# A change to a kernel

A Trainium2 kernel in raw Bass. Each change is traced through the code before it is run; then its result is given, and at the end why.

## The inputs

From the reference program:

~~~python
D_MODEL = 1024
BATCH = 1
SEQ = 256
DEPTH = 2
HEAD_DIM = 64
MOBA_HEADS = 8
MOBA_BLOCK = 256
MOBA_TOPK = 3
SB_HEADS = 8
MLA_HEADS = 8
MLA_Q_LORA = 256
MLA_KV_LORA = 128
MLA_NOPE = 64
MLA_ROPE = 32
MLA_V = 64
MLA_QK = MLA_NOPE + MLA_ROPE
ROPE_THETA = 500000.0
PARTIAL_ROT = HEAD_DIM // 4
Q_BLOCK = 128
D_FF = 2816
N_BRANCH = 3
BRANCH_W = 512
N_SUB = 3
EPS = 1e-6
MOBA_W = MOBA_HEADS * HEAD_DIM
SB_W = SB_HEADS * HEAD_DIM
SPLIT_1 = 3 * MOBA_W
SPLIT_2 = SPLIT_1 + 3 * SB_W
SPLIT_3 = SPLIT_2 + MLA_Q_LORA
SPLIT_4 = SPLIT_3 + MLA_KV_LORA
SPLIT_5 = SPLIT_4 + MLA_ROPE
N_IN = SPLIT_5 + N_BRANCH * D_MODEL
ROPE_THETA_2 = 10000.0
NORM_EPS = 1e-6
BIG = 1e9
NSA_HEADS = 8
NSA_KV_GROUPS = 2
NSA_HEADS_PER_GROUP = NSA_HEADS // NSA_KV_GROUPS
CMP_BLOCK = 32
CMP_STRIDE = 16
CMP_HIDDEN = 256
SLC_BLOCK = 64
SLC_TOPK = 16
WINDOW = 512
NSA_WIDTH = NSA_HEADS * HEAD_DIM
NSA_KV_WIDTH = NSA_KV_GROUPS * HEAD_DIM
DIFF_HEADS = 4
DIFF_QK_WIDTH = DIFF_HEADS * 2 * HEAD_DIM
def setup_inputs(seed=0):
    out = dict(first_inputs(seed))
    for name, value in second_inputs(seed + 1).items():
        if name != "x":
            out[name + "_2"] = value
    return out
def setup_inputs(seed=0):
    import zlib
    import numpy as np
    out = dict(_drawn_inputs(seed))
    spreads = {}
    factors = {'mla_q_norm': 4.281,
     'cmp_pos_k_2': 25.289,
     'cmp_k_w2_2': 2.675,
     'cmp_pos_v_2': 5.178,
     'diff_lq1_2': 4.712,
     'diff_lk1_2': 8.0,
     'diff_lq2_2': 3.483,
     'diff_lk2_2': 8.0,
     'diff_subln_2': 4.208,
     'sgu_norm_2': 8.0,
     'b_merge_2': 8.0,
     'sgu_b_2': 3.443,
     'ffn_norm_2': 2.92}
    for name, (base, spread) in spreads.items():
        noise = np.random.default_rng([zlib.crc32(name.encode()), seed]).standard_normal(out[name].shape)
        drawn = base * np.exp(spread * noise) if base else spread * noise
        out[name] = __import__('jax').numpy.asarray(drawn.astype(out[name].dtype))
    for name, factor in factors.items():
        out[name] = (out[name] * factor).astype(out[name].dtype)
    return out
~~~

## The kernel

This version passes the check below. Parts that the changes do not touch are left out, as marked.

~~~python
import math
from collections import Counter
from contextlib import ExitStack, contextmanager
import numpy as np
import concourse.bass as bass
from concourse import mybir
F32 = mybir.dt.float32
F32R = mybir.dt.float32r
I32 = mybir.dt.int32
ALU = mybir.AluOpType
ACT = mybir.ActivationFunctionType
AX = mybir.AxisListType
P = 128
S = 256
D = 1024
KD = D // P
DEPTH = 2
# ... lines 18 to 21 left out
TW = 2048
RING = 3
# ... lines 24 to 26 left out
MLA_QK = MLA_NOPE + MLA_ROPE
C_CMP, N_CMP = 32, (S - 32) // 16 + 1
# ... lines 29 to 66 left out
LAYER1 = {
    "a_ready": 22, "ada_full0": 36, "ada_full1": 36, "ada_used": 72, "arg_ready": 8, "e_ready": 16, "fills":
    37, "g_chunks": 22, "gates": 12, "gt_ready": 2, "gu_free": 22, "gb_ready": 22, "ga_ready": 22, "ub_ready": 22, "ua_ready": 22, "h_ready": 27, "hh_ready": 27, "hi_ready":
    105, "kr_ready": 1, "l_ready": 8, "lo_ready": 105, "m_free": 6, "merges": 6, "mh_ready": 2, "ml_ready": 2,
# ... lines 71 to 77 stand in the diff
    "ct_ready": 1, "cx_ready": 1, "e_ready": 24, "fills": 32, "g_chunks": 11, "gates": 12, "gh_pre": 1,
    "gh_ready": 1, "gl_ready": 1, "gu_free": 11, "gb_ready": 11, "ga_ready": 11, "ub_ready": 11, "ua_ready": 11, "h_ready": 16, "hh_ready": 16, "hi_ready": 75, "hx_ready": 2,
    "lam_exp": 1, "lam_pre": 1, "lo_ready": 75, "m_free": 6, "merges": 6, "mh_ready": 2, "mix_done": 1,
# ... lines 81 to 87 stand in the diff
            "raw_full2": 2, "sil_ready": 2, "tile_used": 6}
ADA_BESIDE_1 = {"ada_used": 6, "ada_full0": 3, "ada_full1": 3}
# ... lines 90 to 99 left out
    def counts(self, name):
        self.n[name] += 1
        return self.sems[name], UNIT.get(name, 1)
    def next(self, name, k=1):
        self.n[name] += k
        return self.sems[name], self.value(name, self.n[name])
# ... lines 106 to 110 left out
        before = Counter(self.n)
# ... lines 112 to 120 left out
def build(nc, w, ada, xin, cin, posin, const_in, block1_in, par1_in, block2_in, norms2_in, out):
    ctx = ExitStack()
    with ctx:
# ... lines 124 to 126 left out
        whi = sb("whi", [RING, TW], F32R)
        wlo = sb("wlo", [RING, TW], F32R)
        x = sb("x", [KD, S])
        hx = sb("hx", [2, KD, S], F32R)
        hhi, hlo = hx[:, 0, :, :], hx[:, 1, :, :]
# ... lines 132 to 144 left out
        rstd = sb("rstd", [2, S])
# ... lines 146 to 168 left out
        ps = ctx.enter_context(nc.psum_tensor("ps", [P, 8, 512], F32))
        def c(name, rows=P):
            a, b = CONSTS[name]
            return const[0:rows, a:b]
# ... lines 173 to 181 left out
        sq = set_a[:, 0:8, :]
        tmp = set_a[:, 8:16, :]
        ident = c("ident")
        acc = ps[:, 0:4, :].rearrange("p b (c s) -> p (b c) s", c=2)
# ... lines 186 to 192 stand in the diff
                 "yhi_ready", "y_ready",
                 "z_ready", "zm_ready", "l_ready", "sp_ready", "r_ready", "arg_ready", "w_ready",
# ... lines 195 to 275 left out
        def _(sp):
# ... lines 277 to 291 left out
            sp.dma_start(out, tmp).then_inc(s_out, 16)
            sp.wait_ge(s_out, 16)
        @block.tensor
        def _(pe):
            T = Tally(pe, sems)
            mm = nc.tensor.matmul
            free6 = [None]
            fresh_h = [False]
            def blocks(out_ap, pairs, start=True, stop=True, skip=False):
                last = None
                for i, (sh, sl, mh, ml) in enumerate(pairs):
                    first, end = i == 0, i == len(pairs) - 1
                    mm(out_ap, sh, mh, start=start and first, stop=False, skip_group_check=skip)
                    mm(out_ap, sh, ml, start=False, stop=False, skip_group_check=skip)
                    last = mm(out_ap, sl, mh, start=False, stop=stop and end, skip_group_check=skip)
                return last
# ... lines 308 to 311 left out
            def wait_bank6():
                if free6[0]:
                    pe.wait_ge(*T.nth(*free6[0]))
            def open_fill():
                k = T.n["fills"]
                T.n["fills"] += 1
                if k >= 2:
# ... lines 319 to 333 stand in the diff
                                    hhi[:, k, :], hlo[:, k, :]) for k in range(nk)])
                return last
            def tokens(bank, slot):
                for t in range(2):
                    last = blocks(ps[:, bank, t * S:(t + 1) * S],
                                  [(hhi[:, k, t * P:(t + 1) * P], hlo[:, k, t * P:(t + 1) * P],
                                    whi[:, slot, k * S:(k + 1) * S], wlo[:, slot, k * S:(k + 1) * S])
                                   for k in range(KD)])
                return last
            def project(kind):
                slot = tile()
                bank = open_fill()
# ... lines 346 to 356 stand in the diff
            def rotate(perm, src, out_ap):
# ... lines 358 to 361 left out
                mm(out_ap, perm, src, start=True, stop=True).then_inc(*T.counts("rot_ready"))
# ... lines 363 to 367 left out
            def scores(ins, u):
                k = T.n["s_ready"]
                if u >= 2:
                    pe.wait_ge(*T.nth("sm_ready", k - 1))
# ... lines 372 to 375 left out
            def turn(ins, u):
# ... lines 377 to 385 left out
                last.then_inc(*T.counts("t_ready"))
            def weigh(ins, u, before=None):
                per = ins.pair_units
                if u % per == 0:
                    k = T.n["pairs"]
                    T.n["pairs"] += 1
                    if k >= 1:
                        pe.wait_ge(*T.nth("y_ready", k))
# ... lines 394 to 421 left out
            def sticks(beside):
                for s in range(HEADS + 3):
# ... lines 424 to 443 left out
                    if s >= 3:
                        u = s - 3
                        if u % 2 == 0:
                            k = T.n["pairs"]
                            T.n["pairs"] += 1
                            if k >= 1:
                                pe.wait_ge(*T.nth("y_ready", k))
                        pe.wait_ge(*T.next("w_ready"))
# ... lines 452 to 459 left out
            def merge_branch(n):
# ... lines 461 to 470 left out
                last.then_inc(*T.counts("tile_used"))
                free6[0] = ("m_free", T.n["merges"])
            def wait_pairs():
                pe.wait_ge(*T.nth("y_ready", T.n["pairs"]))
            def output_projection():
                for i in range(4):
                    slot = tile()
                    for j in range(2):
                        for half in range(2):
                            if i == j == 0:
                                pe.wait_ge(*T.next("ml_ready"))
                            last = blocks(acc[:, 2 * i + j, :],
                                          [(whi[:, slot, k * 256 + j * P:k * 256 + (j + 1) * P],
                                            wlo[:, slot, k * 256 + j * P:k * 256 + (j + 1) * P],
# ... lines 485 to 501 stand in the diff
                T.n["g_chunks"] += 1
                for bank, summed in ((4, "ga_ready"), (6, "ua_ready")):
# ... lines 504 to 506 left out
                    features_wide(bank, slot).then_inc(*T.counts("tile_used"))
            def down(parity, first=False, end=False):
                slot = tile()
                pe.wait_ge(*T.next("a_ready"))
                for m in range(KD):
                    last = blocks(acc[:, m, :],
                                  [(whi[:, slot, cc * D + m * P:cc * D + (m + 1) * P],
# ... lines 514 to 520 stand in the diff
                down(0, first=True)
                with T.loop((NJ - 3) // 2, FFN_BODY):
                    for parity in (1, 0):
                        gate_up()
                        down(parity)
                gate_up()
                down(1)
                down(0, end=True)
            pe.wait_ge(s_const, 16)
            pe.wait_ge(s_blk1, 32)
            mean()
# ... lines 532 to 538 stand in the diff
                for i in range(4):
                    project("features")
# ... lines 541 to 549 left out
                def beside_moba(s):
# ... lines 551 to 556 left out
                    elif s == 7:
                        slot = tile()
                        features(open_fill(), slot, width=128, chunks=1).then_inc(*T.counts("tile_used"))
# ... lines 560 to 563 left out
                def beside_sticks(s):
                    if s == 0:
                        slot = tile()
                        bank = open_fill()
                        blocks(ps[0:96, bank, 0:S], [(whi[:, slot, k * 96:(k + 1) * 96],
                                                      wlo[:, slot, k * 96:(k + 1) * 96],
                                                      hhi[:, k, :], hlo[:, k, :]) for k in range(KD)])\
                            .then_inc(*T.counts("tile_used"))
                        wait_bank6()
                        pe.wait_ge(*T.next("sq_ready", 2))
                        mm(stat[:, 0, :], c1("inv256"), sq[:, 0, :], start=True, stop=False)
                        mm(stat[:, 0, :], c1("inv256"), sq[:, 1, :], start=False, stop=True)
                        mm(stat[:, 1, :], c1("inv128"), sq[:, 2, :], start=True, stop=True)\
                            .then_inc(*T.counts("stat_ready"))
                        free6[0] = None
                    elif s == 1:
                        slot = tile()
                        wait_h(3)
                        for i in range(4):
                            bank = open_fill()
                            for j in range(2):
                                col = (2 * i + j) * MLA_QK
# ... lines 586 to 590 left out
                            last.then_inc(*T.counts("tile_used" if i == 3 else "part_ready"))
                        pe.wait_ge(*T.nth("pj_out", T.n["fills"] - 4))
                        rotate(c1("perm_mla")[64:96, 64:128], kr, ps[64:128, 6, 0:S])
                    elif s == 2:
                        slot = tile()
                        for i in range(4):
                            bank = open_fill()
                            for j in range(2):
                                col = (2 * i + j) * P
# ... lines 600 to 603 left out
                        for t in range(2):
# ... lines 605 to 610 left out
                            last.then_inc(*T.counts("tile_used" if t == 1 else "part_ready"))
# ... lines 612 to 635 left out
                for half in range(2):
                    merge_gate()
                    merge_gate()
                    if half == 0:
# ... lines 640 to 652 stand in the diff
                pe.wait_ge(s_blk2, layer * 16 + 16)
                free6[0] = None
# ... lines 655 to 661 left out
                for i in range(2):
                    slot = tile()
                    features(open_fill(), slot, chunks=1).then_inc(*T.counts("part_ready"))
                    tokens(open_fill(), slot).then_inc(*T.counts("tile_used"))
# ... lines 666 to 668 left out
                features(open_fill(), slot, width=128, chunks=1).then_inc(*T.counts("tile_used"))
# ... lines 670 to 677 left out
                for kind in range(2):
                    pe.wait_ge(*T.next("xb_ready"))
                    bank = open_fill()
                    for i in range(2):
# ... lines 682 to 687 left out
                        last.then_inc(*T.counts("tile_used"))
# ... lines 689 to 709 left out
                for h in range(HEADS):
                    a = HD * (h % 2)
                    for t in range(2):
                        col = (h - h % 2 + t) * N_CMP
# ... lines 714 to 761 left out
                for i in range(2):
                    pe.wait_ge(*T.next("sq_ready"))
                    if i:
                        pe.wait_ge(*T.nth("rstd_ready", T.n["stat_ready"]))
                    for j in range(2):
                        last = mm(stat[:, j, :], c2("inv128"), sq_od[:, 2 * i + j, :], start=True, stop=True)
                    last.then_inc(*T.counts("stat_ready"))
# ... lines 769 to 778 left out
                for n in (1, 2):
                    for half in range(2):
                        merge_gate()
                        merge_gate()
                        if n == 2 and half == 0:
# ... lines 784 to 795 stand in the diff
            A = nc.scalar.activation
            def split_high():
# ... lines 798 to 800 left out
                if k - (RING - 1) >= 1:
                    act.wait_ge(*T.nth("tile_used", k - (RING - 1)))
                A(whi[:, slot, :], raw[:, slot, :], ACT.Copy).then_inc(*T.counts("hi_ready"))
            def split_ahead():
                if T.n["hi_ready"] < T.n["tile_used"] + RING:
                    split_high()
            def tile_done(wait=True):
                split_ahead()
                if wait:
                    act.wait_ge(*T.next("tile_used"))
                else:
                    T.n["tile_used"] += 1
            def last_tile_done(more, wait):
                if more is None:
                    split_ahead()
                else:
                    with act.If(more):
                        split_ahead()
                tile_done(wait)
# ... lines 820 to 825 left out
            def squares(src, n, ready, dst=None):
                for j in range(n // 2):
                    if ready:
                        act.wait_ge(*T.next(ready))
                    A((sq if dst is None else dst)[:, 2 * j:2 * j + 2, :], src[:, 2 * j:2 * j + 2, :], ACT.Square)\
                        .then_inc(*T.counts("sq_ready"))
# ... lines 832 to 925 left out
            def merged_part(half):
                act.wait_ge(*T.nth("m_free", T.n["gates"] // 2 - 1 + half))
                A(hhi[:, 4 * half:4 * half + 4, :], merged[:, 4 * half:4 * half + 4, :], ACT.Copy, scale=0.5)\
                    .then_inc(*T.counts("mh_ready"))
            def last_merge():
                for half in range(2):
                    for k in range(3):
                        if half == 1 and k == 2:
# ... lines 934 to 943 stand in the diff
                        act.wait_ge(*T.nth("gu_free", T.n["sil_ready"]))
                    A(gate_sum, ps[:, 4:6, S:2 * S], ACT.Copy).then_inc(*T.counts("gb_ready"))
                    split_ahead()
                    act.wait_ge(*T.next("ga_ready"))
                    A(gate_sum, gate_sum, ACT.Silu).then_inc(*T.counts("sil_ready"))
                    act.wait_ge(*T.next("tile_used"))
                    A(up_sum, ps[:, 6:8, S:2 * S], ACT.Copy).then_inc(*T.counts("ub_ready"))
                gate_up()
                gate_up()
                tile_done(False)
                with T.loop((NJ - 3) // 2, FFN_BODY):
                    for _ in range(2):
                        gate_up()
                        tile_done(False)
# ... lines 958 to 964 stand in the diff
                act.dma_start(first_ada[i], ada[i]).then_inc(s_first[i // 4], 16)
# ... lines 966 to 971 left out
            squares(x, KD, "x_ready")
            root()
            split_high()
# ... lines 975 to 982 stand in the diff
                high_parts(1)
# ... lines 984 to 1002 left out
                def beside_sticks(s):
                    if s == 0:
                        A(sq[:, 0:2, :], cq_raw[:, 0:2, :], ACT.Square).then_inc(*T.counts("sq_ready"))
                        A(sq[:, 2, :], cq_raw[:, 2, :], ACT.Square).then_inc(*T.counts("sq_ready"))
# ... lines 1007 to 1009 left out
                        for i in range(3):
                            act.wait_ge(*T.next("t2_ready"))
                            A(smallhi[:, i * S:(i + 1) * S], set_a[:, 4 + i, :], ACT.Copy)\
                                .then_inc(*T.counts("hh_ready"))
# ... lines 1014 to 1034 left out
                        merge_step(s % 3, 1, s // 3)
                use_exp_tanh()
# ... lines 1037 to 1050 stand in the diff
            with T.loop(DEPTH, LAYER2) as layer:
                high_parts()
                act.wait_ge(s_blk2, layer * 16 + 16)
# ... lines 1054 to 1124 left out
                act.wait_ge(*T.next("y_ready", 8))
# ... lines 1126 to 1144 left out
                for half in range(2):
                    for k in range(3):
                        merge_step(k, 1, half)
                    if half == 0:
                        act.wait_ge(*T.next("gh_pre"))
# ... lines 1150 to 1160 stand in the diff
        def _(v):
            T = Tally(v, sems)
            tt, ts, stt = nc.vector.tensor_tensor, nc.vector.tensor_scalar, nc.vector.scalar_tensor_tensor
            def over(ap, n, axis=1):
                shape = list(ap.shape)
                shape.insert(axis, n)
                return ap.unsqueeze(axis).broadcast_to(shape)
            def apart():
                nc.vector.memset(spare[:, :], 0.0)
                v.drain()
            def split_low():
                slot = T.n["lo_ready"] % RING
                v.wait_ge(*T.next("hi_ready"))
                tt(wlo[:, slot, :], raw[:, slot, :], whi[:, slot, :].bitcast(F32), ALU.subtract)\
                    .then_inc(*T.counts("lo_ready"))
            def tile_done(wait=True):
                if T.n["lo_ready"] < T.n["tile_used"] + RING:
                    split_low()
                if wait:
                    v.wait_ge(*T.next("tile_used"))
                else:
                    T.n["tile_used"] += 1
            def last_tile_done(more, wait):
                if more is None:
                    split_low()
                else:
                    apart()
                    with v.If(more):
                        split_low()
                tile_done(wait)
            def ada_unit(out_ap):
                slot = T.n["ada_used"] % 2
                v.wait_ge(*T.next(f"ada_full{slot}"))
                nc.vector.tensor_tensor_reduce(adat[:, slot, :], adat[:, slot, :], cact[:, :], 1.0, 0.0,
                                               ALU.mult, ALU.add, out_ap).then_inc(*T.counts("ada_used"))
            def shift_scale(s):
                v.drain()
                tt(modf[:, s, 0:16], modc[:, s, 0:16], p1("ada_b", 24 * s, 16), ALU.add)
                v.drain()
                stt(out=modf[:, s, 8:16], in0=modf[:, s, 8:16], scalar=1.0, in1=p1("norm_pre", 8 * s, 8),
                    op0=ALU.add, op1=ALU.mult)
                v.drain()
            def gate_of(s, weight):
                v.drain()
                tt(modf[:, s, 16:24], modc[:, s, 16:24], p1("ada_b", 24 * s + 16, 8), ALU.add)
                v.drain()
                stt(out=modf[:, s, 16:24], in0=modf[:, s, 16:24], scalar=1.0, in1=p1("norm_post", 8 * s, 8),
                    op0=ALU.add, op1=ALU.mult)
                if weight != 1.0:
# ... lines 1210 to 1220 stand in the diff
                root()
                for i in range(KD + 1):
                    if i < KD:
                        stt(out=tmp[:, i, :], in0=x[:, i, :], scalar=gain[:, i:i + 1], in1=rstd[:, 0, :],
                            op0=ALU.mult, op1=ALU.mult).then_inc(*T.counts("t2_ready"))
                    m = i - 1
                    if m < 0:
                        continue
                    v.wait_ge(*T.next("hh_ready"))
                    if shift is None:
                        last = tt(hlo[:, m, :], tmp[:, m, :], hhi[:, m, :].bitcast(F32), ALU.subtract)
                    else:
                        last = stt(out=hlo[:, m, :], in0=tmp[:, m, :], scalar=shift[:, m:m + 1],
# ... lines 1234 to 1255 stand in the diff
                tt(scratch, rot, sin, ALU.mult)
                v.drain()
                tt(dst, dst, scratch, ALU.add).then_inc(*T.counts("rope_done"))
                v.drain()
            rot6 = ps[:, 6, :].rearrange("p (c s) -> p c s", c=2)
            def masks(ins, u, e0):
# ... lines 1262 to 1269 left out
                last.then_inc(*T.counts("sm_ready"))
# ... lines 1271 to 1289 left out
            def pair_low(n, pair):
                v.wait_ge(*T.next("yhi_ready"))
                tt(ylo[:, n % 2, pair, :], ps[:, 3, 0:S],
                   yhi[:, n % 2, pair, :].bitcast(F32), ALU.subtract).then_inc(*T.counts("y_ready"))
# ... lines 1294 to 1309 left out
            def sticks(n, beside):
                w0 = T.n["w_ready"]
                for s in range(HEADS + 3):
# ... lines 1313 to 1324 left out
                    if 1 <= s <= HEADS:
                        u = s - 1
                        v.wait_ge(*T.next("l_ready"))
                        stt(out=bufB[:, u % 2, :], in0=bufA[:, u % 2, :], scalar=0.0, in1=bufB[:, u % 2, :],
                            op0=ALU.max, op1=ALU.add).then_inc(*T.counts("sp_ready"))
# ... lines 1330 to 1334 left out
            def merge_step(k, n, half, later=False):
# ... lines 1336 to 1348 left out
                else:
                    stt(out=gs[:, :, :], in0=gs[:, :, :], scalar=1.0, in1=branch, op0=ALU.add, op1=ALU.mult)
                    v.drain()
                    tt(m, m, gs[:, :, :], ALU.add).then_inc(*T.counts("m_free"))
# ... lines 1353 to 1361 left out
            def last_merge(beside=lambda half: None):
                for half in range(2):
# ... lines 1364 to 1367 left out
                    if half == 0:
# ... lines 1369 to 1380 stand in the diff
                    if ada_units == 3:
                        ada_unit(adac[:, i:i + 1])
                def ada(step, turn=None, count=ada_units):
                    def units():
                        for i in range(2 if ada_units == 3 else 0, count):
# ... lines 1386 to 1400 left out
                def gate_up():
# ... lines 1402 to 1404 left out
                    tt(gate_sum, gate_sum, ps[:, 4:6, 0:S], ALU.add).then_inc(*T.counts("ga_ready"))
# ... lines 1406 to 1408 left out
                    tt(up_sum, up_sum, ps[:, 6:8, 0:S], ALU.add).then_inc(*T.counts("ua_ready"))
                    v.drain()
                    v.wait_ge(*T.next("sil_ready"))
                    tt(a32, gate_sum, up_sum, ALU.mult).then_inc(*T.counts("gu_free"))
# ... lines 1413 to 1425 left out
                extra = {3: ADA_BESIDE_1, 2: ADA_BESIDE_2, 0: {}}[ada_units]
# ... lines 1427 to 1431 left out
                gate_up()
# ... lines 1433 to 1439 stand in the diff
            nc.vector.tensor_copy(posf, pos_in[:, :])
            v.drain()
            ts(ang, posf, c("invf"), None, ALU.mult)
            v.drain()
            for i, quarter in enumerate((0.25, 0.0)):
                ts(kf, ang, 1.0 / (2 * math.pi), quarter, ALU.mult, ALU.add)
# ... lines 1446 to 1463 left out
            for i in range(16):
                if i % 4 == 0:
                    v.wait_ge(s_first[i // 4], 64)
                if i == 4:
                    v.wait_ge(s_x, 16)
                    for j in range(4):
# ... lines 1470 to 1477 stand in the diff
            v.wait_ge(s_load, 16 * N_LOADS)
            cos1, sin1 = tables[:, 0, :], tables[:, 1, :]
            cosm, sinm = tables[64:96, 2, :], tables[64:96, 3, :]
            with T.loop(DEPTH, LAYER1) as layer:
                nc.vector.tensor_copy(par1[:, :], par1_all[:, bass.ds(layer * N_PAR1, N_PAR1)])
                shift_scale(0)
                ts(gate_b[:, 0:24], p1("b_gate"), 0.5, None, ALU.mult)
# ... lines 1485 to 1506 left out
                def beside_sticks(s):
                    if s == 0:
# ... lines 1509 to 1512 left out
                        for i in range(3):
                            g = p1("q_norm", i, 1) if i < 2 else p1("kv_norm")
                            stt(out=set_a[:, 4 + i, :], in0=cq_raw[:, i, :], scalar=g, in1=rstd[:, i // 2, :],
                                op0=ALU.mult, op1=ALU.mult).then_inc(*T.counts("t2_ready"))
                        v.drain()
                        for i in range(3):
                            v.wait_ge(*T.next("hh_ready"))
                            tt(smalllo[:, i * S:(i + 1) * S], set_a[:, 4 + i, :],
                               smallhi[:, i * S:(i + 1) * S].bitcast(F32), ALU.subtract)\
                                .then_inc(*T.counts("h_ready"))
# ... lines 1523 to 1541 left out
                def beside_mla(s):
                    if s < 6:
                        merge_step(s % 3, 1, s // 3)
# ... lines 1545 to 1551 stand in the diff
                add_normed(modf[:, 2, 16:24])
            v.nop().then_inc(*T.counts("block1_over"))
            v.wait_ge(*T.next("tab_ready"))
            cos2, sin2 = tables2[:, 0, :], tables2[:, 1, :]
            with T.loop(DEPTH, LAYER2) as layer:
                nc.vector.tensor_copy(norms2[:, :], norms2_all[:, bass.ds(layer * 16, 16)])
                nc.vector.tensor_copy(lam[:, 6:8], c("lam_init")[:, bass.ds(layer * 2, 2)])
                v.drain()
                normed(norms2[:, 0:8])
                v.wait_ge(s_blk2, layer * 16 + 16)
# ... lines 1562 to 1647 left out
                tt(rsum[:, 0, :], esum[:, :, 0], esum[:, :, 1], ALU.add).then_inc(*T.counts("vsum_ready"))
# ... lines 1649 to 1671 left out
                tt(set_b[:, 0:4, :], set_b[:, 0:4, :], u_act, ALU.mult).then_inc(*T.counts("gh_pre"))
                v.drain()
                for half in range(2):
                    for k in range(3):
                        merge_step(k, 1, half)
                    if half == 0:
                        v.wait_ge(*T.next("gh_ready"))
                        tt(ylo[:, 0, :, :], set_b[:, 0:4, :], yhi[:, 0, :, :].bitcast(F32), ALU.subtract)\
# ... lines 1680 to 1690 stand in the diff
                           op0=ALU.mult, op1=ALU.mult)
            last.then_inc(s_final, 1)
        @block.gpsimd
        def _(g):
            g.dma_start(par1_all[:, :], par1_in).then_inc(s_load, 16)
            g.dma_start(norms2_all[:, :], norms2_in[:, 0:16 * DEPTH]).then_inc(s_load, 16)
            g.dma_start(final_norm[:, :], norms2_in[:, 16 * DEPTH:16 * DEPTH + KD]).then_inc(s_load, 16)
# ... lines 1698 to 1737 left out
    half = HD // 2
# ... lines 1739 to 1783 left out
def weight_tiles(inp):
# ... lines 1785 to 1789 left out
    def ffn(wg, wu, wd):
        def down(j):
            put(slab(wd[256 * j:256 * j + 256], 0, D))
        for j in range(NJ):
            put(slab(wg, 256 * j))
            put(slab(wu, 256 * j))
            if j >= 1:
                down(j - 1)
        down(NJ - 1)
    def merge(gates, g0, branch, n_):
        for half in range(2):
# ... lines 1801 to 1881 left out
~~~

## The check

Each version is built for the chip and then run in the instruction-level simulator with its race detector on. The run must end, and the outputs must be finite and agree with the reference within bounds. A version can fail by a data race, a semaphore race, a deadlock, NaN or inf, wrong values, a read of memory that it has not written, or a refusal by the build. The simulator fills memory that was never written with NaN and refuses most reads of bytes that still belong to an earlier tile. The race detector takes semaphore waits and drains, with what follows from them, as order. Queue order serves between TensorE's matmuls and transposes, except in the row-tile case below; on another engine it does not order a compute instruction's write after an earlier compute instruction's read, whatever the distance. It also counts as data races, when nothing orders them, two engines on one PSUM bank and 32-partition quadrant, reads included; two matmuls from different row tiles of one tiling mode into one bank and quadrant; and two Pool instructions in which different Q7 cores both read or both write the same 16 partitions, the cores being counted from each operand's start partition. A wait on an engine's compute instruction covers its earlier compute instructions. Most reads of SBUF or PSUM bytes last written under another tensor's name are refused, padding included.

## Change 1, to the kernel above

~~~diff
--- before.py
+++ after.py
@@ -71,7 +71,7 @@
     "o_ready": 24, "p_ready": 16, "pairs": 12, "part_ready": 8, "pj_out": 37, "pt_ready": 16, "r_ready": 8,
     "raw_full0": 35, "raw_full1": 35, "raw_full2": 35, "rope_done": 9, "rot_ready": 9, "rstd_ready": 7,
     "s_ready": 16, "sil_ready": 22, "sm_ready": 16, "sp_ready": 8, "sq_ready": 26, "stat_ready": 7,
-    "sum_ready": 12, "t2_ready": 27, "t_ready": 16, "tile_used": 105, "w_ready": 8, "x_ready": 12, "y_ready":
+    "sum_ready": 9, "bank_done": 6, "t2_ready": 27, "t_ready": 16, "tile_used": 105, "w_ready": 8, "x_ready": 12, "y_ready":
     12, "yhi_ready": 12, "z_ready": 8, "zm_ready": 8}
 LAYER2 = {
     "a_ready": 11, "aux_out": 5, "aux_ready": 5, "cl_ready": 1, "cp_ready": 1, "cs_ready": 1, "ct_out": 1,
@@ -81,7 +81,7 @@
     "ml_ready": 2, "o_ready": 20, "odt_ready": 4, "oh_ready": 4, "ol_ready": 1, "p_ready": 20, "pairs": 8,
     "part_ready": 2, "pj_out": 32, "pt_ready": 20, "raw_full0": 25, "raw_full1": 25, "raw_full2": 25,
     "rope_done": 8, "rot_ready": 8, "rstd_ready": 4, "s_ready": 24, "sg_ready": 1, "sil_ready": 11,
-    "sm_ready": 24, "sq_ready": 10, "stat_ready": 4, "sum_ready": 4, "t2_ready": 16, "t_ready": 20,
+    "sm_ready": 24, "sq_ready": 10, "stat_ready": 4, "sum_ready": 6, "bank_done": 3, "t2_ready": 16, "t_ready": 20,
     "tile_used": 75, "ug_ready": 1, "vq_ready": 1, "vr_ready": 1, "vs_ready": 1, "vsum_ready": 1, "wt_ready":
     1, "x_ready": 8, "xb32_ready": 2, "xb_ready": 2, "y_ready": 8, "yhi_ready": 4}
 FFN_BODY = {"a_ready": 2, "g_chunks": 2, "gu_free": 2, "gb_ready": 2, "ga_ready": 2, "ub_ready": 2, "ua_ready": 2, "hi_ready": 6, "lo_ready": 6, "raw_full0": 2, "raw_full1": 2,
@@ -186,7 +186,7 @@
         stat = ps[:, 6, :].rearrange("p (c s) -> p c s", c=2)
         names = ["raw_full0", "raw_full1", "raw_full2", "hi_ready", "lo_ready", "tile_used",
                  "ada_full0", "ada_full1", "ada_used", "c_ready", "block1_over", "gt_ready", "first_used",
-                 "x_ready", "sq_ready", "sum_ready", "stat_ready", "t2_ready", "hh_ready", "h_ready",
+                 "x_ready", "sq_ready", "sum_ready", "bank_done", "stat_ready", "t2_ready", "hh_ready", "h_ready",
                  "sil_ready", "gu_free", "a_ready", "gb_ready", "ga_ready", "ub_ready", "ua_ready",
                  "pj_out", "rot_ready", "rope_done",
                  "s_ready", "sm_ready", "e_ready", "p_ready", "t_ready", "pt_ready", "o_ready",
@@ -319,15 +319,18 @@
                     pe.wait_ge(*T.nth("pj_out", k - 1))
                 return 4 + k % 2
             def features(bank, slot, width=256, nk=KD, chunks=2):
+                if fresh_h[0]:
+                    for k in range(KD):
+                        pe.wait_ge(*T.next("h_ready"))
+                        for i in range(chunks):
+                            col = k * width + i * P
+                            last = blocks(ps[:, bank, i * S:(i + 1) * S],
+                                          [(whi[:, slot, col:col + P], wlo[:, slot, col:col + P],
+                                            hhi[:, k, :], hlo[:, k, :])],
+                                          start=(k == 0 and i == 0), stop=(k == KD - 1), skip=True)
+                    fresh_h[0] = False
+                    return last
                 for i in range(chunks):
-                    if fresh_h[0] and i == 0:
-                        for k in range(KD):
-                            pe.wait_ge(*T.next("h_ready"))
-                            blocks(ps[:, bank, 0:S],
-                                   [(whi[:, slot, k * width:k * width + P], wlo[:, slot, k * width:k * width + P],
-                                     hhi[:, k, :], hlo[:, k, :])], start=(k == 0), stop=(k == KD - 1))
-                        fresh_h[0] = False
-                        continue
                     last = blocks(ps[:, bank, i * S:(i + 1) * S],
                                   [(whi[:, slot, k * width + i * P:k * width + (i + 1) * P],
                                     wlo[:, slot, k * width + i * P:k * width + (i + 1) * P],
@@ -346,11 +349,19 @@
                 last = features(bank, slot) if kind == "features" else tokens(bank, slot)
                 last.then_inc(*T.counts("tile_used"))
             def mean():
-                T.n["sq_ready"] += 4
-                for i in range(4):
-                    if i % 2 == 0:
-                        pe.wait_ge(*T.next("sum_ready"))
-                    last = mm(stat[:, 0, :], c("inv1024"), sq[:, i // 2 * 4 + i % 2, :], start=(i == 0), stop=(i == 3))
+                for b in range(4):
+                    pe.wait_ge(*T.next("sq_ready"))
+                    for m in (2 * b, 2 * b + 1):
+                        last = mm(stat[:, 0, :], c("inv1024"), sq[:, m, :], start=(m == 0), stop=(m == KD - 1))
+                last.then_inc(*T.counts("stat_ready"))
+            def bank_mean(b):
+                if b < 3:
+                    pe.wait_ge(*T.next("sum_ready"))
+                    mm(stat[:, 0, :], c("inv1024"), sq[:, 2 * b, :], start=(b == 0), stop=False)
+                    return
+                pe.wait_ge(*T.next("sq_ready", 4))
+                for m in (6, 7):
+                    last = mm(stat[:, 0, :], c("inv1024"), sq[:, m, :], start=False, stop=(m == 7))
                 last.then_inc(*T.counts("stat_ready"))
             def wait_h(n):
                 pe.wait_ge(*T.next("h_ready", n))
@@ -485,17 +496,23 @@
                                             hhi[:, k, :], hlo[:, k, :]) for k in range(4 * half, 4 * half + 4)],
                                           start=(half == 0), stop=(half == 1))
                     last.then_inc(*T.counts("tile_used"))
+                    if i == 2:
+                        wait_bank6()
+                        bank_mean(0)
+                for b in (1, 2, 3):
+                    bank_mean(b)
             def features_wide(bank, slot):
-                for i in range(2):
-                    for k in range(KD):
-                        if fresh_h[0] and i == 0:
-                            pe.wait_ge(*T.next("h_ready"))
-                        col = k * 256 + i * P
-                        mm(ps[:, bank + i, :].rearrange("p (a s) -> p a s", a=2), whi[:, slot, col:col + P],
-                           hx[:, :, k, :], start=(k == 0), stop=False)
-                        last = mm(ps[:, bank + i, 0:S], wlo[:, slot, col:col + P], hhi[:, k, :],
-                                  start=False, stop=(k == KD - 1))
-                    fresh_h[0] = False
+                order = [(i, k) for k in range(KD) for i in range(2)] if fresh_h[0] else \
+                    [(i, k) for i in range(2) for k in range(KD)]
+                for i, k in order:
+                    if fresh_h[0] and i == 0:
+                        pe.wait_ge(*T.next("h_ready"))
+                    col = k * 256 + i * P
+                    mm(ps[:, bank + i, :].rearrange("p (a s) -> p a s", a=2), whi[:, slot, col:col + P],
+                       hx[:, :, k, :], start=(k == 0), stop=False)
+                    last = mm(ps[:, bank + i, 0:S], wlo[:, slot, col:col + P], hhi[:, k, :],
+                              start=False, stop=(k == KD - 1))
+                fresh_h[0] = False
                 return last
             def gate_up():
                 n = T.n["g_chunks"]
@@ -514,7 +531,14 @@
                                     wlo[:, slot, cc * D + m * P:cc * D + (m + 1) * P],
                                     yhi[:, parity, cc, :], ylo[:, parity, cc, :]) for cc in range(2)],
                                   start=first and m % 2 == 0, stop=end, skip=True)
+                    if end and m in (1, 3, 5):
+                        last.then_inc(*T.counts("bank_done"))
+                    if end and m == 5:
+                        bank_mean(0)
                 last.then_inc(*T.counts("tile_used"))
+                if end:
+                    for b in (1, 2, 3):
+                        bank_mean(b)
             def ffn():
                 gate_up()
                 gate_up()
@@ -532,7 +556,6 @@
             with T.loop(DEPTH, LAYER1):
                 fresh_h[0] = True
                 ffn()
-                mean()
                 mean()
                 fresh_h[0] = True
                 free6[0] = None
@@ -640,13 +663,10 @@
                         wait_pairs()
                     merge_branch(2)
                 output_projection()
-                wait_bank6()
                 free6[0] = None
-                mean()
                 mean()
                 fresh_h[0] = True
                 ffn()
-                mean()
                 mean()
             with T.loop(DEPTH, LAYER2) as layer:
                 fresh_h[0] = True
@@ -784,12 +804,9 @@
                             pe.wait_ge(*T.next("gl_ready"))
                         merge_branch(n)
                 output_projection()
-                wait_bank6()
                 free6[0] = None
-                mean()
                 fresh_h[0] = True
                 ffn()
-                mean()
         @block.scalar
         def _(act):
             T = Tally(act, sems)
@@ -934,10 +951,14 @@
                             merged_part(0)
                         merge_step(k, 2, half)
                 merged_part(1)
-            def output_projection():
+            def result_squares(i):
+                A(sq[:, 2 * i:2 * i + 2, :], acc[:, 2 * i:2 * i + 2, :], ACT.Square).then_inc(*T.counts("sq_ready"))
+            def output_projection(squared):
                 for i in range(4):
-                    tile_done(wait=(i == 3))
-            def ffn(more=None):
+                    tile_done(wait=squared or i == 3)
+                    if squared:
+                        result_squares(i)
+            def ffn(squared, more=None):
                 def gate_up():
                     tile_done()
                     if T.n["sil_ready"] >= 1:
@@ -958,7 +979,18 @@
                 gate_up()
                 use_ln_exp()
                 last_tile_done(more, False)
-                last_tile_done(more, True)
+                if more is None:
+                    split_ahead()
+                else:
+                    with act.If(more):
+                        split_ahead()
+                for b in range(4):
+                    if b < 3:
+                        act.wait_ge(*T.next("bank_done"))
+                    else:
+                        act.wait_ge(*T.next("tile_used"))
+                    if squared:
+                        result_squares(b)
             act.dma_start(pos_in, posin.partition_broadcast(P)).then_inc(s_pos, 16)
             act.dma_start(const[:, :], const_in).then_inc(s_const, 16)
             for i in (*range(4, 8), *range(12, 16)):
@@ -975,8 +1007,7 @@
             split_high()
             with T.loop(DEPTH, LAYER1):
                 high_parts(0)
-                ffn()
-                squares(acc, KD, None)
+                ffn(True)
                 root()
                 squares(x, KD, "x_ready")
                 root()
@@ -1037,14 +1068,12 @@
                 attend(mla, 2, beside_mla)
                 last_merge()
                 use_ln_exp()
-                output_projection()
-                squares(acc, KD, None)
+                output_projection(True)
                 root()
                 squares(x, KD, "x_ready")
                 root()
                 high_parts(2)
-                ffn()
-                squares(acc, KD, None)
+                ffn(True)
                 root()
                 squares(x, KD, "x_ready")
                 root()
@@ -1150,11 +1179,11 @@
                         A(yhi[:, 0, :, :], set_b[:, 0:4, :], ACT.Copy).then_inc(*T.counts("gh_ready"))
                 last_merge()
                 use_ln_exp()
-                output_projection()
+                output_projection(False)
                 squares(x, KD, "x_ready")
                 root()
                 high_parts()
-                ffn(layer < DEPTH - 1)
+                ffn(False, layer < DEPTH - 1)
                 squares(x, KD, "x_ready")
                 root()
         @block.vector
@@ -1210,11 +1239,9 @@
                     v.drain()
                     ts(modf[:, s, 16:24], modf[:, s, 16:24], weight, None, ALU.mult)
                 v.drain()
-            def square_sums():
-                for i in (0, 4):
-                    v.wait_ge(*T.next("sq_ready", 2))
-                    tt(sq[:, i:i + 2, :], sq[:, i:i + 2, :], sq[:, i + 2:i + 4, :], ALU.add)\
-                        .then_inc(*T.counts("sum_ready"))
+            def bank_sum(b):
+                v.wait_ge(*T.next("sq_ready"))
+                tt(sq[:, 2 * b, :], sq[:, 2 * b, :], sq[:, 2 * b + 1, :], ALU.add).then_inc(*T.counts("sum_ready"))
             def root():
                 v.wait_ge(*T.next("rstd_ready"))
             def normed(gain, shift=None):
@@ -1234,22 +1261,27 @@
                                    in1=hhi[:, m, :].bitcast(F32), op0=ALU.add, op1=ALU.subtract)
                     last.then_inc(*T.counts("h_ready"))
             def add_normed(gate_):
-                square_sums()
+                for b in range(3):
+                    bank_sum(b)
+                T.n["sq_ready"] += 1
                 root()
-                for m in (0, 4):
-                    tt(tmp[:, m:m + 4, :], acc[:, m:m + 4, :], over(rstd[:, 0, :], 4), ALU.mult)
-                v.drain()
-                for m in range(KD):
-                    last = stt(out=x[:, m, :], in0=tmp[:, m, :], scalar=gate_[:, m:m + 1], in1=x[:, m, :],
-                               op0=ALU.mult, op1=ALU.add)
-                    if m % 2:
-                        last.then_inc(*T.counts("x_ready"))
-                square_sums()
-            def add_plain():
-                for j in range(4):
-                    tt(x[:, 2 * j:2 * j + 2, :], x[:, 2 * j:2 * j + 2, :], acc[:, 2 * j:2 * j + 2, :], ALU.add)\
-                        .then_inc(*T.counts("x_ready"))
-                square_sums()
+                for half in range(2):
+                    for b in (2 * half, 2 * half + 1):
+                        tt(tmp[:, 2 * b:2 * b + 2, :], acc[:, 2 * b:2 * b + 2, :], over(rstd[:, 0, :], 2), ALU.mult)
+                    v.drain()
+                    for m in range(4 * half, 4 * half + 4):
+                        last = stt(out=x[:, m, :], in0=tmp[:, m, :], scalar=gate_[:, m:m + 1], in1=x[:, m, :],
+                                   op0=ALU.mult, op1=ALU.add)
+                        if m % 2:
+                            last.then_inc(*T.counts("x_ready"))
+                T.n["sq_ready"] += 4
+            def add_plain(b):
+                tt(x[:, 2 * b:2 * b + 2, :], x[:, 2 * b:2 * b + 2, :], acc[:, 2 * b:2 * b + 2, :], ALU.add)\
+                    .then_inc(*T.counts("x_ready"))
+                if b:
+                    bank_sum(b - 1)
+                if b == 3:
+                    T.n["sq_ready"] += 1
             def rope(dst, src, rot, cos, sin, scratch):
                 v.wait_ge(*T.next("rot_ready"))
                 tt(dst, src, cos, ALU.mult)
@@ -1369,12 +1401,14 @@
                         beside(0)
                 merged_part(1)
                 beside(1)
-            def output_projection(after=lambda: None):
+            def output_projection(plain, after=lambda: None):
                 for i in range(4):
                     if i == 3:
                         after()
-                    tile_done(wait=(i == 3))
-            def ffn(ada_units=0, ada_if=None, after=lambda: None, more=None):
+                    tile_done(wait=plain or i == 3)
+                    if plain:
+                        add_plain(i)
+            def ffn(ada_units=0, ada_if=None, after=lambda: None, more=None, plain=False):
                 chunk = [0]
                 modulations = modc[:, :, :].rearrange("p a b -> p (a b)")
                 def unit(i):
@@ -1433,7 +1467,19 @@
                 last_tile_done(more, False)
                 ada(10, count=2)
                 after()
-                last_tile_done(more, True)
+                if more is None:
+                    split_low()
+                else:
+                    apart()
+                    with v.If(more):
+                        split_low()
+                for b in range(4):
+                    if b < 3:
+                        v.wait_ge(*T.next("bank_done"))
+                    else:
+                        v.wait_ge(*T.next("tile_used"))
+                    if plain:
+                        add_plain(b)
             v.wait_ge(s_const, 16)
             v.wait_ge(s_pos, 16)
             posf, ang, kf = bufA[:, 0, 0:S], bufA[:, 1, 0:S], bufB[:, 0, 0:S]
@@ -1470,8 +1516,7 @@
                         v.nop().then_inc(*T.counts("x_ready"))
                 nc.vector.tensor_tensor_reduce(first_ada[i], first_ada[i], cact[:, :], 1.0, 0.0, ALU.mult, ALU.add,
                                                modc[:, 0, i:i + 1]).then_inc(*T.counts("first_used"))
-                if i == 7:
-                    square_sums()
+            T.n["sq_ready"] += 4
             split_low()
             split_low()
             v.wait_ge(s_blk1, 32)
@@ -1545,7 +1590,7 @@
                         last_modulation(16 + s)
                 attend(mla, 2, beside_mla)
                 last_merge(lambda half: last_modulation(22 + half))
-                output_projection(lambda: (gate_of(1, 1.0), shift_scale(2)))
+                output_projection(False, lambda: (gate_of(1, 1.0), shift_scale(2)))
                 add_normed(modf[:, 1, 16:24])
                 normed(modf[:, 2, 8:16], modf[:, 2, 0:8])
                 ffn(ada_units=2, ada_if=layer < DEPTH - 1, after=lambda: gate_of(2, 0.5))
@@ -1680,11 +1725,9 @@
                             .then_inc(*T.counts("gl_ready"))
                 last_merge()
                 v.nop().then_inc(*T.counts("mix_done"))
-                output_projection()
-                add_plain()
+                output_projection(True)
                 normed(norms2[:, 8:16])
-                ffn(more=layer < DEPTH - 1)
-                add_plain()
+                ffn(more=layer < DEPTH - 1, plain=True)
             root()
             for m in range(KD):
                 last = stt(out=tmp[:, m, :], in0=x[:, m, :], scalar=final_norm[:, m:m + 1], in1=rstd[:, 0, :],
~~~

### Trace

1. The diff, in order.
 - Tables: LAYER1 `sum_ready` goes 12 to 9 with `bank_done` 6; LAYER2 `sum_ready` goes 4 to 6 with `bank_done` 3; `names` gains `bank_done`.
 - PE `features`: with fresh h, the k loop goes outermost over both 256-column halves of one bank.
 - PE `mean` waits on four `sq_ready`; new `bank_mean(b)` waits on `sum_ready` for b<3 and on 4 `sq_ready` for b=3, writing `stat` (bank 6).
 - PE `output_projection`: `wait_bank6` and `bank_mean(0)` after tile 2, the other three after tile 3.
 - PE `features_wide`: k outermost when h is fresh.
 - PE `down(end)`: `bank_done` at m = 1, 3, 5, `bank_mean(0)` at m = 5, the rest after `tile_used`. Some later `mean()` calls go.
 - ACT: `result_squares(i)` on acc bank i, per tile or per `bank_done`; separate `squares(acc...)` calls go.
 - Vector: `square_sums` becomes `bank_sum(b)`; `add_normed` does three sums first; `add_plain(b)` runs per bank; `output_projection` and `ffn` take `plain`.
 - Vector start: the `square_sums` at i==7 goes, replaced by `T.n["sq_ready"] += 4`.

2. Counts. Layer 1 calls `add_normed` three times (after ffn, projection, ffn), each with `for b in range(3): bank_sum(b)`, so 9 `sum_ready`. Two ffns give 6 `bank_done`. Layer 2 has two plain passes, `bank_sum` at b = 1, 2, 3 for banks 0, 1, 2: 6 sums, and one ffn: 3 `bank_done`. The tables agree. For `sq_ready` in layer 1, PE takes 4 in each `bank_mean(3)` and 4 in each `mean`: 24, plus 2 from the MLA statistics, 26 as printed.

3. Opening mean. ACT's `squares(x, KD, "x_ready")` increments `sq_ready` four times, one pair of chunks each. PE's b-th wait reads chunks 2b and 2b+1, so eight matmuls accumulate in `stat[:, 0, :]` with start at m=0 and stop at m=7. Vector no longer sums here, and nothing in it needs `sum_ready`. This place closes, and `sum_ready` is still 0 when the layer loop starts.

4. `features` with fresh h. Does chunk 1 accumulate on stale data without a start of its own? The first matmul, k=0 and i=0, has start and clears the whole 2 KiB bank's bits, as the Trainium skill's PSUM page states. At k=0, i=1, the columns S:2S have clear bits, so the first write overwrites and later ones add. At k=7 both halves are complete. The suspicion falls away.

5. `features_wide`, fresh. Order is (0,0), (1,0), (0,1), ... to (1,7). Banks `bank` and `bank+1` each get their own start at k=0. The `h_ready` wait stands before i=0 of each k, and i=1 follows in the same PE queue: 8 waits, each ahead of its readers. Sound.

6. `down(0, end=True)`, in the first layer-1 ffn. PE runs m = 0..7 over acc chunks, two per bank. m=1 increments `bank_done` to 1, m=3 to 2, m=5 to 3. Then, still inside the loop, `if end and m == 5: bank_mean(0)` executes `pe.wait_ge(*T.next("sum_ready"))`, that is, `sum_ready` >= 1. Chunks 6 and 7, and `last.then_inc(*T.counts("tile_used"))` after the loop, come later in PE's queue.

7. Who brings `sum_ready` to 1 here? The only increments are in `bank_sum`. It is called from `add_plain` and from `add_normed`. In this ffn `plain` has its default False, so Vector's loop reads:
 `if b < 3: v.wait_ge(*T.next("bank_done"))`
 `else: v.wait_ge(*T.next("tile_used"))`
 `if plain: add_plain(b)`.
 Trip b=0 passes at `bank_done` 1, b=1 at 2, b=2 at 3. Trip b=3 waits for the ffn's last tile. No `bank_sum` is issued in any trip; the layer's first is in `add_normed`, after `ffn` returns.

8. Might the awaited `tile_used` be an earlier tile's? The ffn has 33 tiles (NJ = 11, three each). Vector's preceding `last_tile_done(more, False)` counts `down(1)`, the second last, through `T.n["tile_used"] += 1`; the final `T.next` names the 33rd. PE has issued 32 increments when it stands at m=5, since the 33rd sits on m=7's matmul. So Vector needs 33 with 32 posted.

9. Could ACT break the ring? ACT passes its three `bank_done` waits and issues `result_squares(0)`, `(1)`, `(2)`, raising `sq_ready` by 3. It then waits for the same `tile_used`. It never increments `sum_ready`. PE waits for Vector's sum, Vector waits for PE's last tile, and ACT waits for that tile as well. Both steps are unconditional engine waits, and an engine wait holds what follows in its stream, so this cycle is independent of timing.

10. The projection of layer 1 has the same shape. PE calls `bank_mean(0)` after i=2, before tile 3. Vector's `output_projection(False, ...)` has `tile_done(wait=plain or i == 3)`, which waits for tile 3 before `add_normed` issues `bank_sum(0)`. It is a second cycle, reached only if the first were absent.

11. The plain passes differ. In layer 2, `add_plain(1)` calls `bank_sum(0)` after two banks are finished, before the last tile. ACT's `squares(x, KD, "x_ready")` follows its own `ffn(False, ...)`, however, which waits on the final `tile_used`; `bank_sum(0)` waits for `sq_ready` from that later call. PE meanwhile stands at m=5 or after tile 2. For the ffn this also closes a ring: PE needs the sum, the sum needs ACT's square, and ACT needs tile 33. In the projection, ACT's `tile_done(wait=squared or i == 3)` likewise waits for tile 3.

12. Bank sharing, briefly. ACT reads acc bank b only after that bank's matmul has incremented `bank_done` or `tile_used`, while PE writes other banks. Bank 6 in `bank_mean(0)` follows Vector's sum, behind Vector's `up_sum` read and, through `sq_ready`, ACT's `ub_ready` read. No collision appears ahead of the stall.

13. Weighing: the matmul reorderings and counts hold. The cycle of steps 6 to 9 is certain on every schedule and lies in the first ffn of the first layer, ahead of any output. The forecast is that the run stops with PE on `sum_ready` >= 1, and Vector and ACT on the last `tile_used`.

Verdict before the run: it deadlocks (chance of passing: 3 in 100).

### Result

The version deadlocked.

~~~text
DeadlockException: Deadlock detected!
simulate(): machine quiescent with 34 timeline(s) still parked — deadlock:
  core 0 I-12561: parked on SemWait { wait: SyncWait { sync_type: semaphore, id: 104, ant_name: Some("lo_ready"), wait_mode: sem_ge_reg, wait_value: None, wait_reg: Some("SP_tmp_78") }, receive_overhead_ns: 0 }
  core 0 I-12687: parked on SemWait { wait: SyncWait { sync_type: semaphore, id: 105, ant_name: Some("tile_used"), wait_mode: sem_ge_reg, wait_value: None, wait_reg: Some("DVE_tmp_10200") }, receive_overhead_ns: 11 }
  core 0 I-12727: parked on SemWait { wait: SyncWait { sync_type: semaphore, id: 108, ant_name: Some("ada_used"), wait_mode: sem_ge_reg, wait_value: None, wait_reg: Some("Pool_tmp_12511") }, receive_overhead_ns: 8 }
  core 0 I-7808: parked on SemWait { wait: SyncWait { sync_type: semaphore, id: 105, ant_name: Some("tile_used"), wait_mode: sem_ge_reg, wait_value: None, wait_reg: Some("Activation_tmp_7805") }, receive_overhead_ns: 8 }
  core 0 I-807: parked on SemWait { wait: SyncWait { sync_type: semaphore, id: 115, ant_name: Some("sum_ready"), wait_mode: sem_ge_reg, wait_value: None, wait_reg: Some("PE_tmp_804") }, receive_overhead_ns: 29 }
[cut]
~~~

## Trying a fix

Steps 6 to 9 found it: `I-807` is PE on `sum_ready`; `I-12687` and `I-7808` are Vector and ACT on `tile_used`. Steps 10 and 11 give the sister rings. Each early sum and square must precede its engine's last-tile wait. The message is cut.

~~~diff
--- before.py
+++ after.py
@@ -952,11 +952,13 @@
                         merge_step(k, 2, half)
                 merged_part(1)
-            def result_squares(i):
-                A(sq[:, 2 * i:2 * i + 2, :], acc[:, 2 * i:2 * i + 2, :], ACT.Square).then_inc(*T.counts("sq_ready"))
+            def result_squares(i, squared):
+                src = acc if squared else x
+                if not squared:
+                    act.wait_ge(*T.next("x_ready"))
+                A(sq[:, 2 * i:2 * i + 2, :], src[:, 2 * i:2 * i + 2, :], ACT.Square).then_inc(*T.counts("sq_ready"))
             def output_projection(squared):
                 for i in range(4):
                     tile_done(wait=squared or i == 3)
-                    if squared:
-                        result_squares(i)
+                    result_squares(i, squared)
             def ffn(squared, more=None):
                 def gate_up():
@@ -990,6 +992,5 @@
                     else:
                         act.wait_ge(*T.next("tile_used"))
-                    if squared:
-                        result_squares(b)
+                    result_squares(b, squared)
             act.dma_start(pos_in, posin.partition_broadcast(P)).then_inc(s_pos, 16)
             act.dma_start(const[:, :], const_in).then_inc(s_const, 16)
@@ -1181,9 +1182,7 @@
                 use_ln_exp()
                 output_projection(False)
-                squares(x, KD, "x_ready")
                 root()
                 high_parts()
                 ffn(False, layer < DEPTH - 1)
-                squares(x, KD, "x_ready")
                 root()
         @block.vector
@@ -1262,6 +1261,4 @@
                     last.then_inc(*T.counts("h_ready"))
             def add_normed(gate_):
-                for b in range(3):
-                    bank_sum(b)
                 T.n["sq_ready"] += 1
                 root()
@@ -1409,4 +1406,6 @@
                     if plain:
                         add_plain(i)
+                    elif i < 3:
+                        bank_sum(i)
             def ffn(ada_units=0, ada_if=None, after=lambda: None, more=None, plain=False):
                 chunk = [0]
@@ -1481,4 +1480,6 @@
                     if plain:
                         add_plain(b)
+                    elif b < 3:
+                        bank_sum(b)
             v.wait_ge(s_const, 16)
             v.wait_ge(s_pos, 16)
~~~

Vector now sums banks 0 to 2 before its last-tile wait, and layer 2's ACT squares each `x` pair as `x_ready` comes, so PE's first `sum_ready` has a producer in all four passes. Totals stay: 9 and 6 sums, 26 and 10 `sq_ready`, 8 `x_ready` in layer 2. The remaining risk is a second fault beyond the first ffn, such as a left-out alias of `set_a` or the fresh `features` order, neither yet run. Chance of passing: 82 in 100.

The patched version passed the check.

The pass, with no chip run, confirms that the cycles are gone and the counts close; no run tested either layer's edits alone. The patch cures the fault and keeps the early `bank_mean(0)`. "Each early sum and square must precede" is too strong: before the last tile PE awaits only bank 0's sum. "Vector now sums banks 0 to 2 before its last-tile wait" holds for the normed passes alone: in the plain ones `add_plain(3)` calls `bank_sum(2)` after that wait. The "four passes" are four kinds, since layer 1 runs `ffn` twice. ACT's `bank_done` waits in the plain `ffn` add nothing to `x_ready` and could go, with their count kept in `T.n`.

## Why change 1 failed

The rule comes from the code: an engine's wait holds the rest of its stream, so a wait placed before a tile needs a supplier that does not first wait for that tile, either itself or through another engine. Earlier, `mean()` followed `ffn()`, so every tile was issued before PE waited for a sum. The Trainium skill's hang page lists an unsatisfiable set of semaphore waits as a cause, so a chip would hang too (not run).

The trace in hindsight. Steps 6 to 9 decided it, and the first run bears them out. Recounts agree: 3 x 3 sums and 2 x 3 `bank_done` in layer 1, 2 x 3 sums and 3 `bank_done` in layer 2, 11 x 3 = 33 tiles, 26 `sq_ready`. The rings of steps 10 and 11 lay behind the first and were not run by themselves. The patched version changes the lines of each: Vector's `bank_sum(i)` in the projection for step 10, ACT's squares on `x_ready` for step 11. Step 12's bank 6 order rests partly on left-out lines; the pass found no collision there.

To carry over. When a wait moves into the middle of a producer's tile loop, check on each path (here plain and not plain) that the engines supplying it, directly or through another engine, do not first wait for a tile that is finished only after it.
